# A change to a kernel

A Trainium2 kernel in raw Bass. Each change is traced through the code before it is run; then its result is given, and at the end why.

## The inputs

From the reference program:

~~~python
D_MODEL = 1024
BATCH = 1
SEQ = 256
DEPTH = 2
DEC_BATCH = 8
DEC_SEQ = 4
PAST_LEN = 256
PAGE_SIZE = 128
POOL_WIDTH = D_MODEL // 4
POOL_WINDOWS = (2, 4, 8, 16)
POOL_GROUPS = len(POOL_WINDOWS)
POOL_GROUP_WIDTH = POOL_WIDTH // POOL_GROUPS
POOL_BUF = max(POOL_WINDOWS) - 1
CONV_WIDTH = D_MODEL // 4
CONV_K = 31
CONV_BUF = CONV_K - 1
ATT_HEADS = 4
ATT_HEAD_DIM = D_MODEL // 8
ATT_WIDTH = ATT_HEADS * ATT_HEAD_DIM
ROT_DIM = ATT_HEAD_DIM // 4
ROPE_THETA = 500000.0
MOBA_BLOCK = 256
MOBA_TOPK = 3
MOBA_QUERY_ROWS = 128
MIX_WIDTH = POOL_WIDTH + CONV_WIDTH + ATT_WIDTH
IN_WIDTH = POOL_WIDTH + 2 * CONV_WIDTH + 3 * ATT_WIDTH
N_MEM = 256
MEM_HEADS = 4
MEM_HEAD_DIM = D_MODEL // MEM_HEADS
D_FF = ((8 * D_MODEL // 3 + 127) // 128) * 128
EPS = 1e-6
kernel_name = 'hybrid_pool_conv_moba_decoder_step'
~~~

The reference program's inputs, by name, type and shape:

~~~text
x_prompt: float32 [1, 256, 1024]
x_sample: float32 [8, 4, 1024]
cache_att_k: float32 [2, 20, 128, 4, 128]
cache_att_v: float32 [2, 20, 128, 4, 128]
cache_mem_k: float32 [2, 8, 256, 4, 256]
cache_mem_v: float32 [2, 8, 256, 4, 256]
state_pool: float32 [2, 8, 15, 256]
state_conv: float32 [2, 8, 30, 256]
page_table: int32 [8, 2]
mem_prompt: float32 [1, 256, 1024]
ln_ffn1: float32 [2, 1024]
w_ffn1_in: float32 [2, 1024, 5632]
w_ffn1_out: float32 [2, 2816, 1024]
ln_mix: float32 [2, 1024]
w_in: float32 [2, 1024, 2304]
pool_w: float32 [2, 4, 64, 64]
pool_scale: float32 [2, 256]
conv_dw_w: float32 [2, 31, 256]
conv_dw_b: float32 [2, 256]
conv_ln_g: float32 [2, 256]
conv_ln_b: float32 [2, 256]
conv_pw_w: float32 [2, 256, 256]
conv_pw_b: float32 [2, 256]
att_q_norm: float32 [2, 128]
att_k_norm: float32 [2, 128]
w_out: float32 [2, 1024, 1024]
ln_cross: float32 [2, 1024]
ln_mem: float32 [2, 1024]
w_cq: float32 [2, 1024, 1024]
w_ckv: float32 [2, 1024, 2048]
cq_norm: float32 [2, 256]
ck_norm: float32 [2, 256]
w_co: float32 [2, 1024, 1024]
ln_ffn2: float32 [2, 1024]
w_ffn2_in: float32 [2, 1024, 5632]
w_ffn2_out: float32 [2, 2816, 1024]
~~~

## The kernel

This version passes the check below. Parts that the changes do not touch are left out, as marked.

~~~python
from contextlib import ExitStack
import numpy as np
import concourse.bass as bass
from concourse import mybir
F32 = mybir.dt.float32
F32R = mybir.dt.float32r
I32 = mybir.dt.int32
ACT = mybir.ActivationFunctionType
ALU = mybir.AluOpType
AX = mybir.AxisListType
P = 128
D_MODEL, SEQ, DEPTH, SAMPLES, NEW, PAST, PAGE = 1024, 256, 2, 8, 4, 256, 128
TS = SAMPLES * NEW
T = SEQ + TS
KD = D_MODEL // P
D_FF = ((8 * D_MODEL // 3 + 127) // 128) * 128
KF = D_FF // P
POOL_W, CONV_W, HEADS, DH = 256, 256, 4, 128
ATT_W = HEADS * DH
WINDOWS = (2, 4, 8, 16)
PBUF, CONV_K = max(WINDOWS) - 1, 31
CBUF = CONV_K - 1
N_MEM, MDH = 256, 256
PAGES = PAST // PAGE
ROPE_DIM, THETA = DH // 4, 500000.0
EPS = 1e-6
MASKED = -1e30
PX = PBUF + SEQ + SAMPLES * (PBUF + NEW)
CX = CBUF + SEQ + SAMPLES * (CBUF + NEW)
# ... lines 30 to 44 stand in the diff
PARAMS_BY_POOL = ("conv_dw_w", "conv_dw_b", "conv_ln_g", "conv_ln_b", "conv_pw_b")
PARAMS_BY_ACT = tuple(_n for _n in PROWS if _n not in PARAMS_BY_POOL)
CX_ORDER = []
# ... lines 48 to 57 stand in the diff
                        *((_n, 0, 1) for _n in MIX_ORDER), ("wout", 4, 4),
                        ("cq", 4, 4), ("ckv", 8, 0), *((_n, 0, 1) for _n in CX_ORDER), ("co", 4, 4), ("f2in", KF, KF),
                        ("f2out", 12, 4)):
    if _nu:
        UNITS[_name] = _u
    TURNS.setdefault(_name, []).extend(range(_t, _t + _nt))
    _u += _nu
    _t += _nt
N_UNITS = _u
# ... lines 67 to 74 stand in the diff
    c = np.zeros((P, N_CONST), np.float32)
    def put(name, a):
        c[:a.shape[0], COLS[name][0]:COLS[name][0] + a.shape[1]] = a
# ... lines 78 to 83 left out
    pick = np.zeros((P, 33), np.float32)
    pick[:, 1] = 1.0
    put("pick", pick)
    inv, first = np.zeros((P, 2), np.float32), np.zeros((P, 2, max(WINDOWS)), np.float32)
    for g, win in enumerate(WINDOWS):
        rows = slice(64 * (g % 2), 64 * (g % 2) + 64)
# ... lines 90 to 92 left out
    put("inv_first", first.reshape(P, -1))
    half = ROPE_DIM // 2
# ... lines 95 to 103 stand in the diff
        cursor = [nc.sbuf_base + (-nc.sbuf_base) % 64]
        def at(name, shape, dt, offset):
# ... lines 106 to 111 left out
        def sb(name, shape, dt=F32):
            return at(name, shape, dt, region(int(np.prod(shape))))
        raw = sb("raw_weights", [2, UNIT])
        w_hi = sb("w_hi", [2, UNIT], F32R)
        w_lo = sb("w_lo", [2, UNIT], F32R)
        x = sb("x_residual", [KD, T])
        const = sb("shape_consts", [N_CONST])
        prm_all = sb("params_all", [DEPTH, N_PROWS])
        ck_gain = sb("ck_gain", [MDH])
        pool_w = sb("pool_w_blocks", [2, P])
        pw_w = sb("conv_pw_w", [2, CONV_W])
# ... lines 123 to 128 stand in the diff
        h_hi = at("h_hi", [KD, T], F32R, h_at)
# ... lines 130 to 135 left out
        sprobs = at("att_sample_probs", [PAST + TS], F32, hl0 + 6144)
# ... lines 137 to 145 left out
        qk_squares = at("qk_squares", [KD, T], F32, y_at)
        probs = at("att_probs", [HEADS, 384], F32, y_at)
        qk_rms = at("qk_rms", [T], F32, y_at + 4 * KD * T)
        rope_tmp = at("rope_tmp", [2, T], F32, y_at + 4 * KD * T + 4 * T)
# ... lines 150 to 152 left out
        norm_r = sb("norm_r", [T])
# ... lines 154 to 172 left out
        param_rows = at("param_rows", [DEPTH, P], F32, kt_at)
# ... lines 174 to 184 left out
        v_t = az("v_t", [HEADS, T])
        k_tok = az("k_tok", [3, ATT_W])
        v_tok = az("v_tok", [3, ATT_W])
        pxt = az("pool_ext", [2, PX])
        cxt = az("conv_ext", [2, CX])
        pool_d = az("pool_diff", [2, PX])
        fresh = az("fresh", [4, TS])
        probs_t = az("att_probs_t", [HEADS, 384])
# ... lines 193 to 201 left out
        G = ctx.enter_context(nc.psum_tensor("pairs", [P, 2, 2, 512], F32))
        M = ctx.enter_context(nc.psum_tensor("fixed", [P, 4, 512], F32))
        SCORES, STAT, OUTS, NEWS = 0, 1, 2, 3
        def sem(name):
            return ctx.enter_context(nc.semaphore(name))
        raw_landed = [sem(f"raw_landed{i}") for i in range(2)]
        hi_ready, lo_ready, unit_used = sem("hi_ready"), sem("lo_ready"), sem("unit_used")
        acc_ready, acc_free = sem("acc_ready"), sem("acc_free")
        ident_landed, const_landed, rows_landed, pages_landed = (sem(n) for n in ("ident_landed", "const_landed", "rows_landed", "pages_landed"))
        mem_turned, mem_taken = sem("mem_turned"), sem("mem_taken")
        act_rows_landed = sem("act_rows_landed")
# ... lines 213 to 218 left out
        gate_ready, zsq_ready, rq_ready, z_normed, z_done = (
# ... lines 220 to 222 left out
        pooled, fresh_ready = sem("pooled"), sem("fresh_ready")
        kv_landed = [sem(f"kv_landed{i}") for i in range(4)]
        conv_new_done = sem("conv_new_done")
        act_landed = [sem(f"act_landed{i}") for i in range(2)]
        s_rows_out = sem("s_rows_out")
# ... lines 228 to 233 stand in the diff
        p_bias, p_exp, p_probs = sem("p_bias"), sem("p_exp"), sem("p_probs")
        conv_done, ln_sum, ln_centred, ln_sq, ln_var, ln_root, ln_out, conv_silu = (
            sem(n) for n in ("conv_done", "ln_sum", "ln_centred", "ln_sq", "ln_var", "ln_root", "ln_out", "conv_silu"))
        y_ready, m_ready, mk_sq, mk_root, mk_ready = (
            sem(n) for n in ("y_ready", "m_ready", "mk_sq", "mk_root", "mk_ready"))
# ... lines 239 to 242 left out
        sp_passed, pool_passed, pe_passed = sem("sp_passed"), sem("pool_passed"), sem("pe_passed")
        x_sample_rows = mem_kt[0:TS, 1, 0:4, :].rearrange("p k c -> p (k c)")
        def cc(name, parts=P):
            return const[0:parts, COLS[name][0]:COLS[name][1]]
        ident = cc("ident")
        def par(L, name, k=0):
            r = PROWS[name][0] + k
            return prm_all[:, L, r:r + 1]
        def ap(t, offset, dims, parts=P, part0=0):
            full = t[part0:part0 + parts]
            return bass.AP(tensor=full.tensor, offset=full.offset + offset, ap=[[full.ap[0][0], parts], *dims])
        def into_row(e):
            at_e = COLS["pick"][0] + 1 - e
            return const[:, at_e:at_e + 32]
        def quadrant(g):
# ... lines 258 to 263 stand in the diff
        eps = sm(0)
        def pool_diff(c):
            return pool_d[:, c, :]
        def diagonal(c):
# ... lines 268 to 274 stand in the diff
            for c in range(2):
                ins = dve.tensor_copy(diagonal(c), M[:, SCORES, c * P:(c + 1) * P].rearrange("p (h b t) -> p b h t", h=HEADS, b=SAMPLES))
            return ins
        def head_rows(h):
            return slice(TS * h, TS * h + TS)
# ... lines 280 to 289 left out
        def half_value(L, i, u, half):
            return L * (2 * RING_UNITS) + i * 4 + (2 * u + half + 1)
        def half_inc(u, half):
            return 1 + (2 * (RING_UNITS - N_UNITS) if (u == N_UNITS - 1 and half) else 0)
        def turn_value(L, i, t):
            return L * N_TURNS + i * 2 + (t + 1)
        def passed(L, i, t):
            return turn_value(L, i, t) + 2
        def release(u):
            prev = u - 2
            if prev < 0:
                return "turn", -1
            for name in UNITS:
                nu = {"f1out": 12, "f2out": 12}.get(name)
# ... lines 304 to 313 stand in the diff
                    return OUT_PARTS[(u - UNITS[f]) % 3]
# ... lines 315 to 334 left out
        def load_params(eng, names, landed):
# ... lines 336 to 341 stand in the diff
                    src = src.rearrange("l (c p) -> c l p", p=P)
                eng.dma_start(param_rows[r:r + n, :, :], src).then_inc(landed, 16)
        block = ctx.enter_context(nc.Block())
        @block.sync
        def _(sp):
# ... lines 347 to 353 stand in the diff
                if gates:
                    dst = dst.rearrange("p (k g c) -> p k g c", g=2, c=P)
# ... lines 356 to 362 stand in the diff
                    load(L, FIRST, UNITS[name] + j, v[L, j], gates=True)
                if L == 0 and name == "f1in":
                    sp.dma_start(const[:, P:], a["shape_constants"][:, P:]).then_inc(const_landed, 16)
                    sp.dma_start(rows_in[:, 1, :, :], a["mem_prompt"].rearrange("o (c p) d -> p (o c) d", p=P)).then_inc(mem_landed, 16)
                    sp.dma_start(pages[:, :], a["page_table"].rearrange("(o b) c -> o (b c)", o=1)).then_inc(pages_landed, 16)
# ... lines 368 to 370 left out
            def ffn_out(L, name, w):
                v = w.rearrange("l (k p) (m c) -> l m p k c", p=P, c=256)
# ... lines 373 to 378 stand in the diff
                    load(L, 0, UNITS[name] + n, v[L, m])
# ... lines 380 to 386 stand in the diff
                square(L, "co", a["w_co"], range(4))
# ... lines 388 to 468 left out
                    pool.tensor_scalar(conv_acc[:, c, SEQ:T], ap(tap_products, 0, [[CONV_K, TS]]), par(L, "conv_dw_b", c), None, ALU.add)
# ... lines 470 to 480 left out
                for name, tile in (("att_k", k_tok), ("att_v", v_tok)):
# ... lines 482 to 512 left out
        def _(act):
            def copy(out, in_):
                return act.activation(out, in_, ACT.Copy)
            def split(L, i, u, base=0):
                n = chunks_of(u) * 128
                act.wait_ge(raw_landed[u % 2], raw_value(L, i, u))
                kind, n_before = release(u)
# ... lines 520 to 529 stand in the diff
                    act.wait_ge(start_taken, 6)
                elif n == 0:
                    act.wait_ge(acc_free, passed(L - 1, 0, TURNS["f2out"][m]))
                else:
                    act.wait_ge(acc_free, passed(L, 0, TURNS[("", "f1out", "wout", "co")[n]][m]))
# ... lines 535 to 574 left out
            for L in range(DEPTH):
# ... lines 576 to 597 left out
                def prompt_exp(h):
                    act.wait_ge(p_bias, L * 2 + 1)
                    for c, s in ((0, slice(0, 128)), (1, slice(128, 384))):
                        act.activation(probs[:, h, s], probs[:, h, s], ACT.Exp, bias=sm(16 + 2 * h + c), scale=DH ** -0.5,
                                       accum_out=sm(24 + 2 * h + c)).then_inc(p_exp, 1)
                for n in range(9):
                    split(L, 0, UNITS["win"] + n + 1)
                    if n == 0:
                        norm_root(L, 1)
# ... lines 607 to 632 stand in the diff
                act.wait_ge(acc_ready, passed(L, 0, t))
                for c in range(2):
                    act.activation(y_hi[:, c, :], G[:, t % 2, c, 0:T], ACT.Copy, scale=par(L, "pool_scale", c)).then_inc(y_rounded, 1)
# ... lines 636 to 715 left out
        def _(dve):
            def tt(out, in0, in1, op):
                return dve.tensor_tensor(out, in0, in1, op)
            def stt(out, in0, scalar, in1, op0, op1):
                return dve.scalar_tensor_tensor(out, in0, scalar, in1, op0, op1)
# ... lines 721 to 730 stand in the diff
                    if k < n and items[k][0] is not None:
                        items[k][0]()
                    if 1 <= k <= n:
                        _, src, hi, lo = items[k - 1]
                        dve.tensor_copy(hi, src)
                    if k >= 2:
                        _, src, hi, lo = items[k - 2]
# ... lines 738 to 756 left out
            def scaled(out, in_):
                return tt(out, in_, ap(norm_r, 0, [[0, 2], [1, T]]), ALU.mult)
            def free(ins):
                return ins.then_inc(acc_free, 1)
            def acc(L, t, i=0):
                dve.wait_ge(acc_ready, passed(L, i, t))
                return G[:, t % 2, :, :]
# ... lines 764 to 837 left out
            for L in range(DEPTH):
# ... lines 839 to 846 left out
                def pool_new(c):
                    return pxt[:, c, PBUF + SEQ:].rearrange("p (b r) -> p b r", b=SAMPLES)
                pair = acc(L, TURNS["state_in"][0])
                for c in range(2):
# ... lines 851 to 853 left out
                    last = dve.tensor_copy(pool_new(c)[:, :, 0:PBUF], pair[:, 1, 120 * c:120 * c + 120].rearrange("p (b r) -> p b r", b=SAMPLES))
                free(last)
                def taps(j0, j1):
                    for j in range(j0, j1):
                        w = PROWS["conv_dw_w"][0] + 2 * j
                        for c in range(2):
                            out, src = conv_acc[:, c, 0:SEQ], cxt[:, c, j:j + SEQ]
                            if j == 0:
                                dve.tensor_scalar(out, src, prm_all[:, L, w + c:w + c + 1], par(L, "conv_dw_b", c), ALU.mult, ALU.add)
# ... lines 863 to 882 stand in the diff
                dve.drain()
# ... lines 884 to 930 stand in the diff
                    out = ap(probs, 2 * j * 384, [[384, 2], [256, 2], [1, P]])
# ... lines 932 to 935 left out
                dve.tensor_reduce(peak[:, :, 0], probs[:, :, 0:P], AX.X, ALU.max, negate=True)
# ... lines 937 to 951 stand in the diff
                dve.tensor_copy(sprobs[:, 0:PAST], M[:, SCORES, 0:PAST])
                tt(sprobs[:, PAST:], M[:, NEWS, 0:TS], cc("own"), ALU.add)
                dve.drain()
# ... lines 955 to 973 stand in the diff
                last.then_inc(ln_centred, 1)
# ... lines 975 to 980 stand in the diff
                    last = stt(y_lo[:, c, :], pair[:, c, 0:T], par(L, "pool_scale", c), y_hi[:, c, :].bitcast(F32), ALU.mult, ALU.subtract
                               ).then_inc(y_ready, 1)
                free(dve.drain())
# ... lines 984 to 1133 left out
        def _(pe):
            def mm(out, lhsT, rhs, start=True, stop=True, **kw):
                return pe.matmul(out, lhsT, rhs, start=start, stop=stop, **kw)
            def take(L, t, i=0):
                pe.wait_ge(acc_free, turn_value(L, i, t))
                return G[:, t % 2, :, :]
# ... lines 1140 to 1158 left out
            def h(k):
                return h_hi[:, k, :], h_lo[:, k, :]
# ... lines 1161 to 1207 left out
            for n in range(6):
                if n >= 4:
                    pe.wait_ge(start_taken, n - 3)
                if n == 4:
                    for k in range(KD):
# ... lines 1213 to 1219 stand in the diff
                    for e in range(2):
# ... lines 1221 to 1226 left out
            for L in range(DEPTH):
# ... lines 1228 to 1231 left out
                for c in range(2):
                    for half in range(2):
                        turn(pair[:, 0, 240 * c + 120 * half:240 * c + 120 * half + 120], conv_rows[0:120, half, c * P:(c + 1) * P], 120)
# ... lines 1235 to 1244 stand in the diff
                        ins = mm(M[head_rows(hd), SCORES, 0:PAST], diag[:, 0, b * HEADS + hd, :], att_kt[:, b % 2, hd, :],
                                 b == 0, b == SAMPLES - 1, skip_group_check=True)
                    ins.then_inc(score_done, 1)
                def att_turned(b):
                    pair = take(L, TURNS["att_k"][b])
                    pe.wait_ge(kv_sem(False, b), kv_value(L, False, b))
                    for hd in range(HEADS):
                        for c in range(PAGES):
                            col = 256 * (hd % 2) + P * c
                            ins = turn(pair[:, hd // 2, col:col + P], att_kv[:, b % 2, c, hd * P:(hd + 1) * P])
                    ins.then_inc(acc_ready, 1)
# ... lines 1256 to 1300 stand in the diff
                    pair = take(L, TURNS["att_pt"][j])
# ... lines 1302 to 1307 left out
                    ins.then_inc(acc_ready, 1)
# ... lines 1309 to 1319 stand in the diff
                    for hd in range(HEADS):
                        turn(pair[0:n, 0, hd * P:(hd + 1) * P], z[:, HEADS + hd, c * P:c * P + n])
                        ins = turn(pair[0:n, 1, hd * P:(hd + 1) * P], v_t[:, hd, c * P:c * P + n])
                    ins.then_inc(acc_ready, 1)
# ... lines 1324 to 1348 left out
                ins.then_inc(acc_ready, 1)
                pe.wait_ge(ln_sq, L + 1)
                for c in range(2):
# ... lines 1352 to 1358 stand in the diff
                def att_values(b):
# ... lines 1360 to 1442 left out
                for n in range(4):
# ... lines 1444 to 1451 left out
                    for b in (2 * n, 2 * n + 1):
                        if b == 1:
                            pe.wait_ge(r_ready, L * 2 + 2)
                            for j in range(2):
                                pair = take(L, TURNS["cq_root"][j])
                                for e in range(2):
                                    hd = 2 * j + e
                                    ins = mm(pair[:, e, 0:T], from_row(hd, 0), cq_rms[quadrant(hd), :])
# ... lines 1460 to 1466 stand in the diff
                ckv(4)
                ckv(5)
                pe.wait_ge(mk_ready, L * 8 + 8)
                for j in range(2):
# ... lines 1471 to 1476 left out
                    ins.then_inc(acc_ready, 1)
                pe.wait_ge(s_probs, L * 2 + 2)
                for c in range(2):
# ... lines 1480 to 1486 stand in the diff
                    for e in range(2):
# ... lines 1488 to 1547 left out
    ins = {key[3:]: nc.dram_tensor(key, a.shape, _mybir.dt.from_np(a.dtype), kind="ExternalInput").ap() for key, a in arrays.items()}
# ... lines 1549 to 1552 left out
~~~

## The check

Each version is built for the chip and then run in the instruction-level simulator with its race detector on. The run must end, and the outputs must be finite and agree with the reference within bounds. A version can fail by a data race, a semaphore race, a deadlock, NaN or inf, wrong values, a read of memory that it has not written, or a refusal by the build. The simulator fills memory that was never written with NaN and refuses most reads of bytes that still belong to an earlier tile.

## Change 1, to the kernel above

~~~diff
--- before.py
+++ after.py
@@ -30,15 +30,15 @@
 ROWS = SAMPLES * HEADS * NEW
 COLS = {}
 _at = 0
-for _name, _n in (("ident", P), ("causal", P), ("own", TS), ("pick", 33), ("inv_win", 2), ("inv_first", 2 * max(WINDOWS)), ("cos", T), ("sin", T), ("swap", ROPE_DIM)):
+for _name, _n in (("ident", P), ("causal", P), ("own", TS), ("pick", 33), ("heads", 32), ("inv_win", 2), ("inv_first", 2 * max(WINDOWS)), ("cos", T), ("sin", T), ("swap", P), ("spread", P)):
     COLS[_name] = (_at, _at + _n)
     _at += _n
 N_CONST = _at
 PROWS = {}
 _at = 0
 for _name, _n in (("ln_ffn1", 8), ("ln_mix", 8), ("ln_cross", 8), ("ln_mem", 8), ("ln_ffn2", 8), ("pool_scale", 2),
-                  ("conv_dw_b", 2), ("conv_ln_g", 2), ("conv_ln_b", 2), ("conv_pw_b", 2), ("att_q_norm", 1),
-                  ("att_k_norm", 1), ("cq_norm", 2), ("conv_dw_w", 2 * CONV_K)):
+                  ("conv_dw_b", 2), ("conv_ln_g", 2), ("conv_ln_b", 2), ("conv_pw_b", 2), ("att_q_norm", 4),
+                  ("att_k_norm", 4), ("cq_norm", 2), ("conv_dw_w", 2 * CONV_K)):
     PROWS[_name] = (_at, _n)
     _at += _n
 N_PROWS = _at
@@ -48,10 +48,9 @@
 for _n in range(4):
     CX_ORDER += ["ckv"] + (["cq_stat"] + ["mem_k"] * 2 + ["cq_root"] * 2 + ["mem_k"] * 2 if _n == 0 else ["mem_k"] * 4)
 CX_ORDER += ["ckv", "ckv", "mkt", "mkt", "ckv", "cx_s", "cx_s", "ckv", "cx_pt", "cx_pt", "cx_o", "cx_o", "cx_so"]
-MIX_ORDER = (["state_in"] + ["win"] * 6 + ["qk_stat", "win"] + ["qk_root"] * 4 + ["win"] + ["rope"] * 2 + ["att_k"] + ["rope"] * 2 + ["att_s", "att_k", "att_s"]
-             + ["att_k"] * 2 + ["win"] + ["att_k"] * 2 + ["att_pt"] * 2 + ["att_k"] * 2 + ["tok"] * 3 + ["pool", "state_out"]
-             + ["att_o"] * 2 + ["pw", "att_so"])
-WIN_COLUMNS = (1, 2, 3, 4, 5, 6, 0, 7, 8)
+MIX_ORDER = (["state_in"] + ["win"] * 2 + ["q"] * 2 + ["win", "qk_stat", "win", "att_k", "win", "att_k"] + ["att_s"] * 2 + ["att_k"] * 4
+             + ["att_pt"] * 2 + ["att_k"] * 2 + ["tok"] * 3 + ["pool", "state_out"] + ["att_o"] * 2 + ["pw", "att_so"])
+WIN_UNITS = (("cols", 1), ("cols", 2), ("q", 0), ("q", 1), ("k", 0), ("k", 1), ("cols", 0), ("cols", 7), ("cols", 8))
 UNITS, TURNS = {}, {}
 _u = _t = 0
 for _name, _nu, _nt in (("f1in", KF, KF), ("f1out", 12, 4), ("win", 9, 0),
@@ -67,8 +66,11 @@
 RING_UNITS = N_UNITS + N_UNITS % 2
 N_TURNS = _t
 assert N_TURNS % 2 == 0
-ROPE_ORDER = (0, 2, 1, 3)
+QUADS = ATT_W // 128
 FIRST = 0
+WIN_USED = {2: 8, 4: 9, 5: 10}
+WIN_TURN = {0: 0, 1: 1, 6: 2, 7: 3, 8: 4}
+USED = 19
 UNIT = 2048
 OUT_PARTS = (8, 8, KF - 16)
 def shape_constants():
@@ -95,9 +97,13 @@
     freq = np.power(np.float32(THETA), -np.arange(half, dtype=np.float32) / np.float32(half)).astype(np.float32)
     pos = np.concatenate([np.arange(SEQ), PAST + np.arange(TS) % NEW]).astype(np.float32)
     ang = (pos[None, :] * freq[:, None]).astype(np.float32)
-    put("cos", np.concatenate([np.cos(ang), np.cos(ang)]).astype(np.float32))
-    put("sin", np.concatenate([-np.sin(ang), np.sin(ang)]).astype(np.float32))
-    put("swap", np.roll(np.eye(ROPE_DIM, dtype=np.float32), half, axis=0))
+    put("cos", np.tile(np.concatenate([np.cos(ang), np.cos(ang)]), (HEADS, 1)).astype(np.float32))
+    put("sin", np.tile(np.concatenate([-np.sin(ang), np.sin(ang)]), (HEADS, 1)).astype(np.float32))
+    put("swap", np.kron(np.eye(HEADS), np.roll(np.eye(ROPE_DIM), half, axis=0)).astype(np.float32))
+    heads = np.zeros((P, 32), np.float32)
+    heads[np.arange(P), np.arange(P) // 32] = 1.0
+    put("heads", heads)
+    put("spread", np.tile(heads.T, (P // 32, 1)))
     return c
 def trunk_kernel(nc, a, o):
     with ExitStack() as ctx:
@@ -123,6 +129,7 @@
         mem_t = sb("mem_normed", [KD, N_MEM])
         diag = sb("diag", [2, SAMPLES * HEADS, TS])
         ones = sb("ones", [P])
+        sample_qk = sb("sample_qk", [HEADS, 2, TS])
         small = sb("small", [96])
         pages = nc.alloc_sbuf_tensor_at("pages", [1, SAMPLES * PAGES], I32, offset=region(SAMPLES * PAGES))
         h_at = region(2 * KD * T)
@@ -228,6 +235,8 @@
         kt_whole, act_passed, dve_passed = sem("kt_whole"), sem("act_passed"), sem("dve_passed")
         gate_in = sem("gate_in")
         r_ready, pool_in, y_rounded = sem("r_ready"), sem("pool_in"), sem("y_rounded")
+        keys_scaled, roots_spread, rope_turned, sample_turned, toks_taken = (
+            sem(n) for n in ("keys_scaled", "roots_spread", "rope_turned", "sample_turned", "toks_taken"))
         v_used, kt_half, score_done = sem("v_used"), sem("kt_half"), sem("score_done")
         q_diag_ready, news_done, s_bias, s_exp, s_probs, s_turned, s_probs_t = (
             sem(n) for n in ("q_diag_ready", "news_done", "s_bias", "s_exp", "s_probs", "s_turned", "s_probs_t"))
@@ -258,6 +267,8 @@
             return slice(32 * g, 32 * g + 32)
         def from_row(g, e):
             return ap(const, COLS["ident"][0] + 32 * g + e, [[0, P]], 32, 32 * g)
+        def to_quadrants(g):
+            return cc("spread")[quadrant(g), :]
         def conv_new(c):
             return cxt[:, c, CBUF + SEQ:].rearrange("p (b r) -> p b r", b=SAMPLES)
         sm = lambda i, n=1: small[:, i:i + n]
@@ -268,7 +279,8 @@
             return ap(diag, c * SAMPLES * HEADS * TS, [[HEADS * TS + NEW, SAMPLES], [TS, HEADS], [1, NEW]])
         def spread_q(dve, att):
             for d in range(1 if att else 2):
-                src = ap(z, (0 if att else d * T) + SEQ, [[NEW, SAMPLES], [T if att else 2 * T, HEADS], [1, NEW]])
+                src = (M[:, :, 0:TS].rearrange("p h (b t) -> p b h t", t=NEW) if att else
+                       ap(z, d * T + SEQ, [[NEW, SAMPLES], [2 * T, HEADS], [1, NEW]]))
                 last = dve.tensor_copy(diagonal(d), src)
             last.then_inc(q_diag_ready, 1)
         def spread_p(dve):
@@ -304,10 +316,27 @@
                 if nu and UNITS[name] <= prev < UNITS[name] + nu:
                     m, q = divmod(prev - UNITS[name], 3)
                     if q < 2:
-                        return "unit", 2 * m + q + (8 if name == "f2out" else 0)
+                        return "unit", 2 * m + q + (11 if name == "f2out" else 0)
                     return "turn", TURNS[name][m]
+            if UNITS["win"] <= prev < UNITS["win"] + 9:
+                n = prev - UNITS["win"]
+                if n in WIN_USED:
+                    return "unit", WIN_USED[n]
+                return "turn", TURNS["q"][1] if n == 3 else TURNS["win"][WIN_TURN[n]]
             name = [n for n in UNITS if UNITS[n] <= prev and (n.startswith("f") or n in ("win", "wout", "cq", "ckv", "co"))][-1]
             return "turn", TURNS[name][prev - UNITS[name]]
+        def by_quadrants(u):
+            return 2 <= u % N_UNITS - UNITS["win"] <= 5
+        def parts(u, half, n):
+            if not by_quadrants(u):
+                return [slice(half * n, half * n + n)]
+            return [slice(half * n + k * ATT_W, half * n + (k + 1) * ATT_W) for k in range(2)]
+        def loaded(tile, u, s):
+            cols = tile[:, u % 2, s]
+            return cols.rearrange("p (h j r) -> p h j r", h=HEADS, j=QUADS) if by_quadrants(u) else cols
+        def laid_out(tile, u, s):
+            cols = tile[:, u % 2, s]
+            return cols.rearrange("p (j h r) -> p h j r", h=HEADS, j=QUADS) if by_quadrants(u) else cols
         def chunks_of(u):
             for f in ("f1out", "f2out"):
                 if UNITS[f] <= u < UNITS[f] + 12:
@@ -336,6 +365,11 @@
             for name in names:
                 r, n = PROWS[name]
                 src = a[name]
+                if name in ("att_q_norm", "att_k_norm"):
+                    for l in range(DEPTH):
+                        four = bass.AP(tensor=src.tensor, offset=src.offset + l * DH, ap=[[32, QUADS], [0, HEADS], [1, 32]])
+                        eng.dma_start(param_rows[r:r + n, l, :].rearrange("j (h r) -> j h r", h=HEADS), four).then_inc(landed, 16)
+                    continue
                 if name == "conv_dw_w":
                     src = src.rearrange("l j (c p) -> (j c) l p", p=P)
                 else:
@@ -347,7 +381,7 @@
             sp.dma_start(const[:, 0:P], a["shape_constants"][:, 0:P]).then_inc(ident_landed, 16)
             sp.dma_start(rows_in[:, 0, :, :], a["x_prompt"].rearrange("o (c p) d -> p (o c) d", p=P)).then_inc(x_landed, 16)
             sp.dma_start(x_sample_rows, a["x_sample"].rearrange("b t d -> (b t) d")).then_inc(x_landed, 16)
-            def load(L, i, u, src, nk=8, gates=False):
+            def load(L, i, u, src, nk=8, gates=False, c=256):
                 sp.wait_ge(lo_ready, half_value(L, i, u, 1))
                 sp.sem_inc(sp_passed, 1)
                 dst = raw[:, u % 2, 0:nk * 256]
@@ -356,7 +390,7 @@
                     for g in range(2):
                         sp.dma_start(dst[:, :, g, :], src[:, :, g, :]).then_inc(raw_landed[u % 2], 16)
                 else:
-                    sp.dma_start(dst.rearrange("p (k c) -> p k c", c=256), src).then_inc(raw_landed[u % 2], 32)
+                    sp.dma_start(dst.rearrange("p (k c) -> p k c", c=c), src).then_inc(raw_landed[u % 2], 32)
             def ffn_in(L, name, w):
                 v = w.rearrange("l (k p) (g m c) -> l m p k g c", p=P, g=2, c=P)
                 for j in range(2):
@@ -373,6 +407,15 @@
                 for m in range(4):
                     for n, nk in enumerate(OUT_PARTS):
                         load(L, 0, UNITS[name] + 3 * m + n, v[L, m, :, 8 * n:8 * n + nk, :], nk)
+            def win(L):
+                by_cols = a["w_in"].rearrange("l (k p) (m c) -> l m p k c", p=P, c=256)
+                for n, (kind, m) in enumerate(WIN_UNITS):
+                    if kind == "cols":
+                        load(L, 0, UNITS["win"] + n, by_cols[L, m])
+                    else:
+                        c0 = 3 * 256 + (ATT_W if kind == "k" else 0)
+                        rows = a["w_in"][L, 4 * m * P:4 * (m + 1) * P, c0:c0 + ATT_W].rearrange("(k p) c -> p k c", p=P)
+                        load(L, 0, UNITS["win"] + n, rows, c=ATT_W)
             def square(L, name, w, order):
                 v = w.rearrange("l (k p) (m c) -> l m p k c", p=P, c=256)
                 for n, m in enumerate(order):
@@ -380,7 +423,7 @@
             for L in range(DEPTH):
                 ffn_in(L, "f1in", a["w_ffn1_in"])
                 ffn_out(L, "f1out", a["w_ffn1_out"])
-                square(L, "win", a["w_in"], WIN_COLUMNS)
+                win(L)
                 square(L, "wout", a["w_out"], range(4))
                 square(L, "cq", a["w_cq"], range(4))
                 square(L, "ckv", a["w_ckv"], range(8))
@@ -520,10 +563,11 @@
                 if kind == "turn":
                     act.wait_ge(acc_ready, passed(L, i, n_before))
                 else:
-                    act.wait_ge(unit_used, L * 16 + n_before + 1)
+                    act.wait_ge(unit_used, L * USED + n_before + 1)
                 for half in range(2):
-                    s = slice(half * n, half * n + n)
-                    copy(w_hi[:, u % 2, s], raw[:, u % 2, s]).then_inc(hi_ready, half_inc(u, half))
+                    for s in parts(u, half, n):
+                        last = copy(laid_out(w_hi, u, s), loaded(raw, u, s))
+                    last.then_inc(hi_ready, half_inc(u, half))
             NORMS = ("ln_ffn1", "ln_mix", "ln_cross", "ln_ffn2")
             def norm_in(L, n, m):
                 if n == 0 and L == 0:
@@ -607,26 +651,40 @@
                     if n == 2:
                         act.wait_ge(gate_in, L + 1)
                         act.activation(conv_gate[:, :, :], conv_gate[:, :, :], ACT.Sigmoid).then_inc(gate_ready, 1)
-                    if 3 <= n <= 6:
-                        act.wait_ge(acc_free, passed(L, 0, TURNS["win"][n - 1]))
-                        act.activation(qk_squares[:, 2 * n - 6:2 * n - 4, :], z[:, 2 * n - 6:2 * n - 4, :], ACT.Square).then_inc(zsq_ready, 1)
-                    if n == 6:
+                    if n in (4, 6):
+                        for j in range(2):
+                            if n == 4:
+                                act.wait_ge(acc_free, passed(L, 0, TURNS["q"][j]))
+                            else:
+                                act.wait_ge(keys_scaled, L * 2 + j + 1)
+                            c = slice(2 * j + (0 if n == 4 else QUADS), 2 * j + 2 + (0 if n == 4 else QUADS))
+                            act.activation(qk_squares[:, c, :], z[:, c, :], ACT.Square).then_inc(zsq_ready, 1)
+                    if n == 7:
                         t = TURNS["qk_stat"][0]
                         act.wait_ge(acc_ready, passed(L, 0, t))
-                        act.activation(qk_rms[:, :], G[:, t % 2, 0, 0:T], ACT.Sqrt, bias=eps, scale=1.0 / DH).then_inc(rq_ready, 1)
-                    if n == 7:
-                        for b in range(4):
+                        act.activation(qk_rms[0:64, :], G[0:64, t % 2, 0, 0:T], ACT.Sqrt, bias=small[0:64, 0:1], scale=1.0 / DH).then_inc(rq_ready, 1)
+                    if n == 8:
+                        for b in range(6):
                             att_keys(b)
-                            if b == 2:
-                                prompt_exp(0)
-                                prompt_exp(1)
-                    if n == 8:
-                        prompt_exp(2)
-                        prompt_exp(3)
-                        for b in range(4, SAMPLES):
+                            if b in (2, 3):
+                                prompt_exp(2 * b - 4)
+                                prompt_exp(2 * b - 3)
+                        for j in range(2):
+                            t = TURNS["att_pt"][j]
+                            act.wait_ge(acc_ready, passed(L, 0, t))
+                            copy(probs_t[:, 2 * j:2 * j + 2, :], G[:, t % 2, :, 0:384]).then_inc(acc_free, 1)
+                        for b in range(6, SAMPLES):
                             att_keys(b)
                 act.wait_ge(s_bias, L * 2 + 1)
                 act.activation(sprobs[:, :], sprobs[:, :], ACT.Exp, bias=sm(5), scale=DH ** -0.5, accum_out=sm(6)).then_inc(s_exp, 1)
+                for c in range(3):
+                    n = P if c < 2 else TS
+                    t = TURNS["tok"][c]
+                    act.wait_ge(acc_ready, passed(L, 0, t))
+                    copy(k_tok[0:n, c, :].rearrange("p (h j r) -> p j h r", h=HEADS, j=QUADS), G[0:n, t % 2, 0, :].rearrange("p (j h r) -> p j h r", j=QUADS, h=HEADS))
+                    act.activation(v_tok[0:n, c, :], G[0:n, t % 2, 1, :], ACT.Copy).then_inc(toks_taken, 1)
+                    act.drain()
+                    act.sem_inc(acc_free, 1)
                 act.wait_ge(ln_centred, L + 1)
                 act.activation(conv_sq[:, :, :], conv_acc[:, :, :], ACT.Square).then_inc(ln_sq, 1)
                 t = TURNS["pool"][0]
@@ -721,10 +779,10 @@
             def split(L, i, u):
                 n = chunks_of(u) * 128
                 for half in range(2):
-                    s = slice(half * n, half * n + n)
                     dve.wait_ge(hi_ready, half_value(L, i, u, half))
-                    tt(w_lo[:, u % 2, s], raw[:, u % 2, s], w_hi[:, u % 2, s].bitcast(F32), ALU.subtract
-                       ).then_inc(lo_ready, half_inc(u, half))
+                    for s in parts(u, half, n):
+                        last = tt(laid_out(w_lo, u, s), loaded(raw, u, s), laid_out(w_hi, u, s).bitcast(F32), ALU.subtract)
+                    last.then_inc(lo_ready, half_inc(u, half))
             def hi_lo(items, done, first_step=None):
                 n = len(items)
                 for k in range(n + 2):
@@ -863,20 +921,22 @@
                             else:
                                 stt(out, src, prm_all[:, L, w + c:w + c + 1], out, ALU.mult, ALU.add)
                         dve.drain()
-                def win(n, j0=0, j1=0):
+                def unit_lo(n, j0=0, j1=0):
                     split(L, 0, UNITS["win"] + n + 1)
                     if n == 0:
                         norm_root(L, 1)
                     dve.drain()
                     taps(j0, j1)
+                def win(n, j0=0, j1=0):
+                    unit_lo(n, j0, j1)
                     if n == 8:
-                        dve.wait_ge(acc_free, passed(L, 0, TURNS["win"][n] - 1))
-                    return acc(L, TURNS["win"][n])
+                        dve.wait_ge(acc_free, passed(L, 0, TURNS["att_k"][0]))
+                    return acc(L, TURNS["win"][WIN_TURN[n]])
                 free(scaled(conv_a[:, :, :], win(0)[:, :, 0:T]))
                 free(scaled(conv_gate[:, :, :], win(1)[:, :, 0:T]))
                 dve.drain()
                 dve.sem_inc(gate_in, 1)
-                free(scaled(z[:, 0:2, :], win(2)[:, :, 0:T]))
+                unit_lo(2)
                 dve.wait_ge(gate_ready, L + 1)
                 tt(cxt[:, :, CBUF:CBUF + SEQ], conv_a[:, :, 0:SEQ], conv_gate[:, :, 0:SEQ], ALU.mult)
                 tt(fresh[:, 2:4, :], conv_a[:, :, SEQ:T], conv_gate[:, :, SEQ:T], ALU.mult)
@@ -884,47 +944,49 @@
                 for c in range(2):
                     last = dve.tensor_copy(conv_new(c)[:, :, CBUF:], fresh[:, 2 + c, :].rearrange("p (b t) -> p b t", b=SAMPLES))
                 last.then_inc(fresh_ready, 1)
-                for n in range(3, 6):
-                    free(scaled(z[:, 2 * n - 4:2 * n - 2, :], win(n, 3 * n - 9, 3 * n - 6)[:, :, 0:T]))
-                taps(9, 12)
+                unit_lo(3, 0, 3)
+                for j in range(2):
+                    free(scaled(z[:, 2 * j:2 * j + 2, :], acc(L, TURNS["q"][j])[:, :, 0:T]))
+                unit_lo(4, 3, 6)
+                unit_lo(5, 6, 9)
+                dve.wait_ge(unit_used, L * USED + WIN_USED[5] + 1)
+                for j in range(2):
+                    scaled(z[:, QUADS + 2 * j:QUADS + 2 * j + 2, :], M[:, 2 * j:2 * j + 2, 0:T]).then_inc(keys_scaled, 1)
+                pair = win(6, 9, 12)
+                tt(pxt[:, :, PBUF:PBUF + SEQ], pair[:, :, 0:SEQ], ap(norm_r, 0, [[0, 2], [1, SEQ]]), ALU.mult)
+                free(tt(fresh[:, 0:2, :], pair[:, :, SEQ:T], ap(norm_r, SEQ, [[0, 2], [1, TS]]), ALU.mult))
+                dve.drain()
+                for c in range(2):
+                    dve.tensor_copy(pool_new(c)[:, :, PBUF:], fresh[:, c, :].rearrange("p (b t) -> p b t", b=SAMPLES))
+                dve.drain()
+                dve.sem_inc(pool_in, 1)
                 dve.wait_ge(rq_ready, L * 2 + 1)
                 acc(L, TURNS["qk_stat"][0])
-                dve.reciprocal(qk_rms[:, :], qk_rms[:, :]).then_inc(r_ready, 1)
+                dve.reciprocal(qk_rms[0:64, :], qk_rms[0:64, :]).then_inc(r_ready, 1)
                 free(dve.drain())
-                pair = win(6)
-                tt(pxt[:, :, PBUF:PBUF + SEQ], pair[:, :, 0:SEQ], ap(norm_r, 0, [[0, 2], [1, SEQ]]), ALU.mult)
-                free(tt(fresh[:, 0:2, :], pair[:, :, SEQ:T], ap(norm_r, SEQ, [[0, 2], [1, TS]]), ALU.mult))
-                dve.drain()
-                for c in range(2):
-                    dve.tensor_copy(pool_new(c)[:, :, PBUF:], fresh[:, c, :].rearrange("p (b t) -> p b t", b=SAMPLES))
-                dve.drain()
-                dve.sem_inc(pool_in, 1)
-                for j in range(4):
-                    pair = acc(L, TURNS["qk_root"][j])
-                    stt(z[:, 2 * j:2 * j + 2, :], z[:, 2 * j:2 * j + 2, :], par(L, "att_q_norm" if j < 2 else "att_k_norm"), pair[:, :, 0:T],
-                        ALU.mult, ALU.mult).then_inc(z_normed, 1)
-                    free(dve.drain())
-                    if j < 3:
-                        taps(12 + j, 13 + j)
-                free(scaled(v_t[:, 0:2, :], win(7, 15, 19)[:, :, 0:T]))
-                for place, j in enumerate(ROPE_ORDER):
-                    if place == 2:
-                        dve.wait_ge(acc_free, passed(L, 0, TURNS["att_k"][0]))
-                        dve.sem_inc(dve_passed, 1)
-                    pair = acc(L, TURNS["rope"][place])
-                    turned = z[0:ROPE_DIM, 2 * j:2 * j + 2, :]
-                    cos2 = ap(const, COLS["cos"][0], [[0, 2], [1, T]], ROPE_DIM)
-                    sin2 = ap(const, COLS["sin"][0], [[0, 2], [1, T]], ROPE_DIM)
-                    free(tt(rope_tmp[0:ROPE_DIM, :, :], pair[0:ROPE_DIM, :, 0:T], sin2, ALU.mult))
-                    tt(turned, turned, cos2, ALU.mult)
-                    dve.drain()
-                    tt(turned, turned, rope_tmp[0:ROPE_DIM, :, :], ALU.add).then_inc(z_done, 1)
-                    dve.drain()
+                free(scaled(v_t[:, 0:2, :], win(7, 12, 14)[:, :, 0:T]))
+                dve.wait_ge(roots_spread, L + 1)
+                for j in range(QUADS):
+                    for g, name in enumerate(("att_q_norm", "att_k_norm")):
+                        c = QUADS * g + j
+                        ins = stt(z[:, c, :], z[:, c, :], par(L, name, j), M[:, OUTS + g, 0:T], ALU.mult, ALU.mult)
+                    if j == 0:
+                        ins.then_inc(z_normed, 1)
+                turned = ap(z, 0, [[QUADS * T, 2], [1, T]])
+                cos2 = ap(const, COLS["cos"][0], [[0, 2], [1, T]])
+                sin2 = ap(const, COLS["sin"][0], [[0, 2], [1, T]])
+                tt(turned, turned, cos2, ALU.mult)
+                dve.wait_ge(rope_turned, L + 1)
+                tt(rope_tmp[:, :, :], M[:, 0:2, 0:T], sin2, ALU.mult)
+                dve.drain()
+                tt(turned, turned, rope_tmp[:, :, :], ALU.add).then_inc(z_done, 1)
+                free(scaled(v_t[:, 2:4, :], win(8, 14, 16)[:, :, 0:T]))
+                dve.wait_ge(sample_turned, L + 1)
                 spread_q(dve, att=True)
-                for j in range(2):
-                    if j == 1:
+                dve.tensor_copy(sample_qk[:, :, :, :], M[:, :, 0:2 * TS].rearrange("p h (g t) -> p h g t", g=2)).then_inc(q_diag_ready, 1)
+                for j in range(2):
+                    if j == 0:
                         dve.wait_ge(acc_free, passed(L, 0, TURNS["att_k"][1]))
-                        dve.sem_inc(dve_passed, 1)
                     pair = acc(L, TURNS["att_s"][j])
                     blocks = pair.rearrange("p e (n c) -> p e n c", n=2)[:, :, :, 0:P]
                     causal4 = ap(const, COLS["causal"][0], [[0, 2], [0, 2], [1, P]])
@@ -937,15 +999,9 @@
                 dve.tensor_reduce(peak[:, :, 1], probs[:, :, P:384], AX.X, ALU.max, negate=True)
                 dve.drain()
                 dve.tensor_scalar(sm(16, 8), sm(72, 8), DH ** -0.5, None, ALU.mult).then_inc(p_bias, 2)
-                taps(19, 27)
-                free(scaled(v_t[:, 2:4, :], win(8)[:, :, 0:T]))
+                taps(16, 24)
                 normalise_probs(dve, L, p_exp, L * 16 + 8, probs, (slice(0, P), slice(P, 384)), p_probs)
-                dve.wait_ge(acc_free, passed(L, 0, TURNS["att_k"][5]))
-                dve.sem_inc(dve_passed, 1)
-                for j in range(2):
-                    pair = acc(L, TURNS["att_pt"][j])
-                    free(dve.tensor_copy(probs_t[:, 2 * j:2 * j + 2, :], pair[:, :, 0:384]))
-                taps(27, CONV_K)
+                taps(24, CONV_K)
                 dve.sem_inc(conv_done, 1)
                 dve.wait_ge(news_done, L + 1)
                 dve.wait_ge(score_done, L * (2 * SAMPLES) + SAMPLES)
@@ -955,19 +1011,10 @@
                 dve.tensor_reduce(sm(64), sprobs[:, :], AX.X, ALU.max, negate=True)
                 dve.drain()
                 dve.tensor_scalar(sm(5), sm(64), DH ** -0.5, None, ALU.mult).then_inc(s_bias, 1)
-                dve.wait_ge(acc_free, passed(L, 0, TURNS["att_k"][SAMPLES - 1]))
-                dve.sem_inc(dve_passed, 1)
-                for c in range(3):
-                    n = P if c < 2 else TS
-                    pair = acc(L, TURNS["tok"][c])
-                    dve.tensor_copy(k_tok[0:n, c, :], pair[0:n, 0, :])
-                    last = dve.tensor_copy(v_tok[0:n, c, :], pair[0:n, 1, :])
-                    free(last)
-                    if c == 0:
-                        dve.wait_ge(s_exp, L * 2 + 1)
-                        dve.reciprocal(sm(7), sm(6))
-                        dve.drain()
-                        dve.tensor_scalar(sprobs[:, :], sprobs[:, :], sm(7), None, ALU.mult).then_inc(s_probs, 1)
+                dve.wait_ge(s_exp, L * 2 + 1)
+                dve.reciprocal(sm(7), sm(6))
+                dve.drain()
+                dve.tensor_scalar(sprobs[:, :], sprobs[:, :], sm(7), None, ALU.mult).then_inc(s_probs, 1)
                 dve.wait_ge(ln_sum, L + 1)
                 for c in range(2):
                     last = stt(conv_acc[:, c, :], M[:, STAT, 0:T], -1.0 / CONV_W, conv_acc[:, c, :], ALU.mult, ALU.add)
@@ -975,6 +1022,7 @@
                 dve.wait_ge(s_turned, L * 2 + 1)
                 spread_p(dve)
                 dve.tensor_copy(new_probs_t[0:TS, :], M[0:TS, SCORES, PAST:PAST + ROWS]).then_inc(s_probs_t, 1)
+                dve.wait_ge(acc_free, passed(L, 0, TURNS["tok"][2]))
                 pair = acc(L, TURNS["pool"][0])
                 dve.wait_ge(y_rounded, L * 4 + 2)
                 for c in range(2):
@@ -1213,7 +1261,7 @@
                         ins = turn(M[:, n % 4, k * TS:(k + 1) * TS], x_sample_rows[:, k * P:(k + 1) * P], TS)
                 elif n == 5:
                     pe.wait_ge(rows_landed, 16 * len(PARAMS_BY_POOL))
-                    pe.wait_ge(act_rows_landed, 16 * len(PARAMS_BY_ACT))
+                    pe.wait_ge(act_rows_landed, 16 * (len(PARAMS_BY_ACT) + 2))
                     for layer in range(DEPTH):
                         ins = turn(M[:, n % 4, layer * N_PROWS:(layer + 1) * N_PROWS], param_rows[0:N_PROWS, layer, :], N_PROWS)
                 else:
@@ -1235,10 +1283,26 @@
                     ins = turn(pair[:, 1, 120 * c:120 * c + 120], pool_rows[0:120, c * P:(c + 1) * P], 120)
                 ins.then_inc(acc_ready, 1)
                 def win(n):
-                    pair = take(L, TURNS["win"][n])
+                    pair = take(L, TURNS["win"][WIN_TURN[n]])
                     unit(L, 0, UNITS["win"] + n, pair, h, wait=h_wait(L, 1))
                     if n == 0:
                         norm(L, 1)
+                def four_chunks(n, banks, first):
+                    u = UNITS["win"] + n
+                    for k in range(4):
+                        if k % 2 == 0:
+                            pe.wait_ge(lo_ready, half_value(L, 0, u, k // 2) + 4)
+                        r_hi, r_lo = h(k + (0 if first else 4))
+                        for j in range(QUADS):
+                            out = banks[j]
+                            s = slice((QUADS * k + j) * P, (QUADS * k + j + 1) * P)
+                            mm(out, w_hi[:, u % 2, s], r_hi, first and k == 0, False)
+                            mm(out, w_hi[:, u % 2, s], r_lo, False, False)
+                            ins = mm(out, w_lo[:, u % 2, s], r_hi, False, not first and k == 3)
+                            if banks is q_banks and not first and k == 3 and j % 2 == 1:
+                                ins.then_inc(acc_ready, 1)
+                    if first or banks is not q_banks:
+                        ins.then_inc(unit_used, 1)
                 def att_scores(b):
                     pe.wait_ge(kt_whole, L * SAMPLES + b + 1)
                     for hd in range(HEADS):
@@ -1256,45 +1320,50 @@
                 def att_keys(b):
                     att_scores(b)
                     att_turned(b + 2)
-                for n in range(6):
-                    win(n)
+                win(0)
+                win(1)
+                q_banks = [take(L, TURNS["q"][j // 2])[:, j % 2, 0:T] for j in range(QUADS)]
+                four_chunks(2, q_banks, True)
+                four_chunks(3, q_banks, False)
+                k_banks = [M[:, j, 0:T] for j in range(QUADS)]
+                four_chunks(4, k_banks, True)
+                four_chunks(5, k_banks, False)
+                win(6)
                 pair = take(L, TURNS["qk_stat"][0])
-                for k in range(KD):
-                    if k % 2 == 0:
-                        pe.wait_ge(zsq_ready, L * 8 + k // 2 + 1)
-                    ins = mm(pair[quadrant(k % 4), 0, 0:T], into_row(k // 4), qk_squares[:, k, :], k < 4, k >= 4)
+                pe.wait_ge(zsq_ready, L * 8 + 4)
+                for j in range(QUADS):
+                    for g in range(2):
+                        ins = mm(pair[quadrant(g), 0, 0:T], cc("heads"), qk_squares[:, QUADS * g + j, :], j == 0, j == QUADS - 1)
                 ins.then_inc(acc_ready, 1)
-                win(6)
+                win(7)
                 pe.wait_ge(r_ready, L * 2 + 1)
-                for j in range(4):
-                    pair = take(L, TURNS["qk_root"][j])
-                    for e in range(2):
-                        hd = 2 * j + e
-                        ins = mm(pair[:, e, 0:T], from_row(hd % 4, hd // 4), qk_rms[quadrant(hd % 4), :])
-                    ins.then_inc(acc_ready, 1)
-                win(7)
-                for place, j in enumerate(ROPE_ORDER):
-                    pair = take(L, TURNS["rope"][place])
-                    pe.wait_ge(z_normed, L * 4 + j + 1)
-                    for e in range(2):
-                        ins = mm(pair[0:ROPE_DIM, e, 0:T], cc("swap"), z[:, 2 * j + e, :])
-                    ins.then_inc(acc_ready, 1)
-                    if place == 1:
-                        att_turned(0)
-                for j in range(2):
-                    if j == 1:
-                        att_turned(1)
-                    pair = take(L, TURNS["att_s"][j])
-                    pe.wait_ge(z_done, L * 5 + 2 * j + 2)
-                    for e in range(2):
-                        hd = 2 * j + e
-                        mm(pair[:, e, 0:P], z[:, hd, 0:P], z[:, HEADS + hd, 0:P])
-                        ins = mm(pair[:, e, P:384], z[:, hd, P:SEQ], z[:, HEADS + hd, 0:SEQ])
-                    ins.then_inc(acc_ready, 1)
-                pe.wait_ge(q_diag_ready, L * 2 + 1)
+                for g in range(2):
+                    ins = mm(M[:, OUTS + g, 0:T], to_quadrants(g), qk_rms[quadrant(g), :])
+                ins.then_inc(roots_spread, 1)
+                att_turned(0)
+                pe.wait_ge(z_normed, L + 1)
+                for g in range(2):
+                    ins = mm(M[:, g, 0:T], cc("swap"), z[:, QUADS * g, :])
+                ins.then_inc(rope_turned, 1)
+                win(8)
+                att_turned(1)
+                pe.wait_ge(z_done, L * 2 + 1)
+                for g in range(2):
+                    for j in range(QUADS):
+                        for hd in range(HEADS):
+                            ins = mm(M[quadrant(j), hd, g * TS:(g + 1) * TS], ident[quadrant(hd), quadrant(hd)], z[quadrant(hd), QUADS * g + j, SEQ:T])
+                ins.then_inc(sample_turned, 1)
+                pairs = [take(L, TURNS["att_s"][j]) for j in range(2)]
+                for q0, at_q, keys in ((0, 0, P), (P, P, SEQ)):
+                    for j in range(QUADS):
+                        for hd in range(HEADS):
+                            ins = mm(pairs[hd // 2][:, hd % 2, at_q:at_q + keys], z[quadrant(hd), j, q0:q0 + P], z[quadrant(hd), QUADS + j, 0:keys],
+                                     j == 0, j == QUADS - 1)
+                            if q0 and j == QUADS - 1 and hd % 2 == 1:
+                                ins.then_inc(acc_ready, 1)
+                pe.wait_ge(q_diag_ready, L * 3 + 2)
                 att_keys(0)
                 att_keys(1)
-                win(8)
                 att_keys(2)
                 att_keys(3)
                 for j in range(2):
@@ -1309,11 +1378,10 @@
                 att_keys(4)
                 att_keys(5)
                 for hd in range(HEADS):
-                    ins = mm(M[head_rows(hd), NEWS, 0:TS], z[:, hd, SEQ:T], z[:, HEADS + hd, SEQ:T])
+                    ins = mm(M[head_rows(hd), NEWS, 0:TS], sample_qk[:, hd, 0, :], sample_qk[:, hd, 1, :])
                 ins.then_inc(news_done, 1)
                 att_scores(SAMPLES - 2)
                 att_scores(SAMPLES - 1)
-                pe.wait_ge(z_done, L * 5 + 4)
                 for c in range(3):
                     pair = take(L, TURNS["tok"][c])
                     n = P if c < 2 else TS
@@ -1352,7 +1420,7 @@
                     ins = mm(M[:, STAT, 0:T], ones[:, :], conv_sq[:, c, :], c == 0, c == 1)
                 ins.then_inc(ln_var, 1)
                 pe.wait_ge(s_probs_t, L * 2 + 1)
-                pe.sem_inc(pe_passed, 1)
+                pe.wait_ge(toks_taken, L * 3 + 3)
                 for hd in range(HEADS):
                     mm(M[head_rows(hd), OUTS, 0:DH], new_probs_t[0:TS, head_rows(hd)], v_tok[0:TS, 2, hd * DH:(hd + 1) * DH], True, False,
                        skip_group_check=True)
@@ -1460,7 +1528,7 @@
                                 ins.then_inc(acc_ready, 1)
                         mem_keys(b)
                         if b == 1:
-                            pe.wait_ge(q_diag_ready, L * 2 + 2)
+                            pe.wait_ge(q_diag_ready, L * 3 + 3)
                         if b > 0:
                             mem_scores(b - 1)
                 mem_scores(SAMPLES - 1)
@@ -1480,7 +1548,7 @@
                     ins = turn(M[:, SCORES, c * P:(c + 1) * P], cx_sprobs[:, c * P:(c + 1) * P])
                 ins.then_inc(s_turned, 1)
                 ckv(6)
-                pe.wait_ge(z_done, L * 5 + 5)
+                pe.wait_ge(z_done, L * 2 + 2)
                 pe.wait_ge(acc_free, passed(L, 0, TURNS["mkt"][1]))
                 for j in range(2):
                     pair = take(L, TURNS["cx_s"][j])
~~~

### Trace

**Step 1. Hunks in order, no judgement.**
- Constants: `heads`, `spread`, and `swap` at P columns; `att_q_norm` and `att_k_norm` take 4 rows each.
- `MIX_ORDER` is redrawn; `WIN_UNITS`, `WIN_USED`, `WIN_TURN` and `USED = 19` are new.
- `cos`, `sin` and `swap` are tiled over four heads.
- `sample_qk` and five semaphores are added; `spread_q` now reads M.
- `release`, `parts`, `loaded` and `laid_out` serve the quadrant units.
- Loads: four-part norm rows, and `win(L)` for 512-column units.
- ACT: split by parts, squares at n = 4 and 6, root on 64 rows, and copies of `att_pt` and `tok`.
- DVE: q from turns, k from M, new norm and rope, `sample_qk`; several `dve_passed` marks are removed.
- PE: `four_chunks`, roots into banks 2 and 3, rope into banks 0 and 1, sample turns, scores by quadrants, `toks_taken`.

**Step 2. Turn count and order.** The new list has 1+2+2+1+1+1+1+1+1+2+4+2+2+3+1+1+2+1+1 = 30 mix turns against 40 before, so parity is kept. `win` holds 5 turns and `WIN_TURN` maps to 0..4; `att_k` holds 1+1+4+2 = 8. PE takes win(0), win(1), q, q, win(6), qk_stat, win(7), att_k0, win(8), att_k1, att_s twice, att_k2..5, att_pt, att_k6..7, tok, which is the list's order.

**Step 3. `unit_used`.** Can a wait be met by the wrong unit? f1out gives 8 increments, win units 2, 4 and 5 give the 9th, 10th and 11th, and f2out gives 8, so 19 per layer. `WIN_USED[5] + 1` = 11 is unit 5's. f2out's offset of 11 agrees. Unit 3 increments `acc_ready` at j = 1 and j = 3 of k = 3, and `release` names `TURNS["q"][1]` for it. All the counts match.

**Step 4. Layout of q and k.** Raw columns are (h j r) and the split writes (j h r). Chunk j of z therefore holds partition 32h+r with feature 32j+r of head h. `parts` gives slices of 512 inside each half of 1024. The load uses c0 = 768 for q and 1280 for k, with 4 row chunks each, filling 2048 elements. `norm` rows are stored as j, (h r), which matches. The ACT rows wait is len+2: two names issue two DMAs each. Legal and consistent.

**Step 5. Banks of M for k.** `four_chunks(4)` starts all four banks. Could DVE or ACT still be reading the norm's STAT? Unit 4's `lo_ready` comes from `unit_lo(3)`, which follows `norm_root(L, 1)` on DVE, so the older read lies behind it; the body of `norm_root` is left out. DVE reads the banks after `unit_used` 11. PE next writes banks 2 and 3 after `r_ready`, behind both `keys_scaled` reads through `zsq_ready` L*8+4. Closed by that wait.

**Step 6. `acc_free`, with two engines incrementing it.** win(8) waits for `passed(att_k[0])`, att_s at j = 0 for att_k[1], and pool for tok[2], so DVE's frees follow ACT's. ACT's order behind DVE for att_k depends on `att_keys`, whose body is left out. `att_pt` follows att_k5 on ACT, and tok follows att_k7 on ACT. Removed `dve_passed` and `pe_passed` marks: no wait on them is printed.

**Step 7. Deadlock walk.** ACT n = 6 splits unit 7 (needs unit 5 used), then waits `keys_scaled`; DVE reaches that after `unit_lo(5)`, whose unit 6 ACT split at n = 5. ACT n = 8 splits unit 9 before `att_keys`, and DVE's win(8) needs that split and att_k0's free. PE reaches att_k0 after `r_ready`, which DVE gives before win(7). Tok copies stand behind ACT's wait for `s_bias`, fed by `att_scores` of sample 7. No cycle appears in the printed lines.

**Step 8. Row tiles.** `sample_turned` uses row quadrant hd and bank hd, so different row tiles never share a bank. In att_s, bank hd takes only row quadrant hd. The Trainium skill's PSUM page says that two TensorE writes from different row tiles of one tiling mode collide when they reach one bank × quadrant with no synchronization between them; here they are apart.

**Step 9. The rope, the riskiest moved access.** PE:
`pe.wait_ge(z_normed, L + 1)`, then
`ins = mm(M[:, g, 0:T], cc("swap"), z[:, QUADS * g, :])` for g = 0, 1, then `ins.then_inc(rope_turned, 1)`.
So PE reads z chunks 0 and 4 at any time after `z_normed`.

DVE increments `z_normed` at j = 0, runs six more `stt` on chunks 1..3 and 5..7, and then issues
`tt(turned, turned, cos2, ALU.mult)`
with `turned = ap(z, 0, [[QUADS * T, 2], [1, T]])`. The offsets are 0 and 4·288 = 1152, which are exactly `z[:, 0, :]` and `z[:, 4, :]`. Only on the next line comes `dve.wait_ge(rope_turned, L + 1)`.

Is there any other edge from PE's two reads to this write? Between the `z_normed` increment and the write, DVE executes no wait at all. The last earlier wait is `roots_spread`, which PE increments before `att_turned(0)` and before the swap matmuls. Hence none.

In the removed lines the order was held: `pair = acc(...)` waited for PE's rope turn before `turned` was multiplied by cos. The change lifts the multiply above the wait that replaced it.

**Step 10. Does timing hide it?** PE runs `att_turned(0)` first, with `take` and `kv_sem` waits, so its swap matmuls can start late, while DVE has only six short instructions before the write. The engines are independent and are ordered only through semaphores, as the Trainium skill's architecture page states. If DVE is first, the swap uses cos-scaled values and the result is wrong; if it is second, the values are right but the accesses remain unordered. This exists in both layers.

**Step 11. Remaining places.** `rope_tmp` reads banks 0 and 1 after `rope_turned`. The final add follows a drain and gives `z_done`, and PE waits L*2+1 before the sample turns. `q_diag_ready` is 3 per layer with waits at +2 and +3; `zsq_ready` stays 8 per layer. `toks_taken` is 3 per layer, waited at L*3+3.

**Step 12. Weighing.** Counts, layout, banks and progress hold in the printed lines. One unordered write after read remains: DVE's cos multiply of z chunks 0 and 4 against PE's swap matmuls of the same bytes. It is present on every schedule as a missing order, so the race detector is expected to report it in layer 0, ahead of any wrong output.

Verdict before the run: it fails with a data race (chance of passing: 6 in 100).

### Result

The version failed with a data race.

~~~text
RaceCondition: Single-core race (core 0)
READ(z_qk_106) without proper synchronization with prior op WRITE(z_qk_106) which is DVE instruction #276, but this READ is only synchronized with DVE instructions through #274.
Prior Instruction I-3557 : DVE TensorScalarPtr wait:S[roots_spread]>=1 out=[dt.float32@z_qk_106_set:[[2304, 128], [1, 288]]] in=[dt.float32@z_qk_106_set:[[2304, 128], [1, 288]], dt.float32@params_all_54_set+50:[[244, 128], [1, 1]], dt.float32@fixed_set+1024:[[2048, 128], [1, 288]]] op0=AluOpType.mult reverse0=False op1=AluOpType.mult reverse1=False apply_transpose=False is_tensor_scalar_addr=False is_scalar_tensor_tensor=True is_tensor_tensor_scan=False negate_second_output=False 
Current Instruction I-3565 : DVE TensorTensor out=[dt.float32@z_qk_106_set:[[2304, 128], [1152, 2], [1, 288]]] in=[dt.float32@z_qk_106_set:[[2304, 128], [1152, 2], [1, 288]], dt.float32@shape_consts_53_set+387:[[1219, 128], [0, 2], [1, 288]]] op=AluOpType.mult 
Prior Instruction Traceback:
  File
~~~

## Trying a fix

The message names a pair within DVE, not step 9's PE reads. I-3557, DVE #276, is the first of eight `stt` calls: it writes z chunk 0 and reads `fixed` at 1024, bank OUTS. I-3565, eight instruction numbers later, is the cos multiply: its step of 1152 takes chunks 0 and 4, and 387 is the first cos column. Nothing between them waits, so the read is ordered only through #274. The change lifted this multiply above its wait. A repair must order both chunk writes before it, and also PE's swap reads. A drain would supply only the former. `rope_turned`, waited first, supplies both: `z_normed` completes with the chunk 4 write I-3558, PE waits for it, reads, then signals. No second such slip shows in the printed lines. The traceback is cut.

~~~diff
--- before.py
+++ after.py
@@ -976,6 +976,6 @@
                 cos2 = ap(const, COLS["cos"][0], [[0, 2], [1, T]])
                 sin2 = ap(const, COLS["sin"][0], [[0, 2], [1, T]])
+                dve.wait_ge(rope_turned, L + 1)
                 tt(turned, turned, cos2, ALU.mult)
-                dve.wait_ge(rope_turned, L + 1)
                 tt(rope_tmp[:, :, :], M[:, 0:2, 0:T], sin2, ALU.mult)
                 dve.drain()
~~~

The wait now precedes every access to `turned`, closing the DVE read after write and PE's unordered reads in both layers. PE needs only `z_normed`, the `qk_stat` free and the page loads before signalling, all independent of the multiply, so no cycle appears. No count or space changes. The remaining risk is a fault hidden so far, chiefly the order of `acc_free` between ACT and DVE, which rests on the left-out body of `att_keys`, or a reader of the tok tiles. Chance of passing: 66 in 100.

The patched version passed the check.

The pass confirms for the simulator that moving `dve.wait_ge(rope_turned, L + 1)` above the multiply orders both the DVE pair and PE's swap reads; the patched version was not run on a chip. It cures the fault and gives up only an overlap that the shared bytes never allowed. The forecast's "page loads" and its doubt about `acc_free` were guesses at left-out lines. The printed code shows no other place to mend.

## Why change 1 failed

The deciding rule is that a Vector read after write needs explicit ordering; it is in the message and on the Trainium skill's VectorE page. Before the change, `free(dve.drain())` followed each norm `stt`, and `acc(L, TURNS["rope"][place])` waited for PE's rope turn before the multiply.

On a chip (not run) the reported pair is likely harmless: seven DVE instructions lie between, and the skill page measured that one intervening op removed the stale read. The unreported PE read against DVE write is a genuine cross-engine hazard, with an outcome that depends on timing.

The trace in hindsight. The outcome was reached by a different pair than the one that the trace expected. Step 9 picked the right line, `tt(turned, turned, cos2, ALU.mult)`, and rightly saw no wait between the `z_normed` increment and it, but tested only PE's reads and never DVE's own preceding `stt` writes.

Step 12's "One unordered write after read remains" stops at the PE pair, and it is false in expecting the detector to report the PE pair: two orders were missing, the second within DVE and reported as a read after write. The PE hazard stands in the failing code, is unreported, and is absent from the patched version, whose wait precedes the multiply.

The pass settles for the simulator the bank, count and progress checks, including steps 5, 6 and 7, which leaned on left-out bodies such as `norm_root` and `att_keys`.

To carry over. When an in-place Vector update is moved ahead of a semaphore wait, check both what that wait ordered: other engines' accesses to the bytes, and the Vector engine's own earlier writes, which need a drain, or a wait on a signal ordered after their completion, before being read.
